# A change to a kernel

A Trainium2 kernel in Tile. Each change is traced through the code before it is run; then its result is given, and at the end why.

## The inputs

From the reference program:

~~~python
D_MODEL = 1024
BATCH = 1
SEQ = 256
DEPTH = 2
CTX_LEN = 256
GRID_W = 64
HEAD_DIM = 64
BRANCH_W = D_MODEL // 2
ATT_HEADS = BRANCH_W // HEAD_DIM
ATT_KV_HEADS = 2
ATT_GROUP = ATT_HEADS // ATT_KV_HEADS
WINDOW = 128
BLOCK = 128
ROPE_BASE = 10000.0
NEG_INF = -1e30
RWKV_HEADS = BRANCH_W // HEAD_DIM
RWKV_W = RWKV_HEADS * HEAD_DIM
W_LORA = 64
A_LORA = 64
G_LORA = 128
DECAY_SCALE = 0.606531
GN_EPS = 64e-5
S5_W = BRANCH_W
S5_GROUP_CH = 16
S5_GROUPS = S5_W // S5_GROUP_CH
S5_STATE = 64
D_FF = 2816
FFN_RES = 0.5
N_BRANCH = 3
N_MOD = 9
ALPHA = (2.0 * DEPTH) ** 0.25
BETA = (8.0 * DEPTH) ** -0.25
LN_EPS = 1e-6
ATT_Q = ATT_HEADS * HEAD_DIM
ATT_KV = ATT_KV_HEADS * HEAD_DIM
ATT_IN = ATT_Q + 2 * ATT_KV
RWKV_IN = 3 * RWKV_W + 2 * W_LORA + A_LORA + G_LORA
N_IN = ATT_IN + RWKV_IN + S5_W + N_BRANCH * D_MODEL
F32 = jnp.float32
kernel_name = 'hybrid_dit_gqa_rwkv7_s5_block'
~~~

The reference program's inputs, by name, type and shape:

~~~text
x: float32 [1, 256, 1024]
c: float32 [1, 1024]
ctx: float32 [1, 256, 1024]
c_ctx: float32 [1024]
w_ada: float32 [2, 1024, 9216]
b_ada: float32 [2, 9216]
ln_g: float32 [2, 3, 1024]
ln_b: float32 [2, 3, 1024]
ffn_w_in: float32 [2, 2, 1024, 5632]
ffn_w_out: float32 [2, 2, 2816, 1024]
w_in: float32 [2, 1024, 6208]
attn_sink: float32 [2, 8]
rwkv_mu: float32 [2, 1856]
rwkv_w0: float32 [2, 2, 512]
rwkv_w2: float32 [2, 2, 64, 512]
rwkv_a0: float32 [2, 512]
rwkv_a2: float32 [2, 64, 512]
rwkv_g2: float32 [2, 128, 512]
rwkv_k_k: float32 [2, 512]
rwkv_k_a: float32 [2, 512]
rwkv_r_k: float32 [2, 8, 64]
rwkv_gn_g: float32 [2, 512]
rwkv_gn_b: float32 [2, 512]
s5_a_re: float32 [2, 2, 32, 64]
s5_a_im: float32 [2, 2, 32, 64]
s5_log_step: float32 [2, 2, 32]
s5_b_re: float32 [2, 32, 64, 16]
s5_b_im: float32 [2, 32, 64, 16]
s5_c_re: float32 [2, 32, 16, 64]
s5_c_im: float32 [2, 32, 16, 64]
s5_d: float32 [2, 512]
s5_glu_w: float32 [2, 512, 512]
s5_glu_b: float32 [2, 512]
branch_proj: float32 [2, 3, 512, 1024]
w_out: float32 [2, 1024, 1024]
~~~

## The kernel

This version passes the check below. Parts that the changes do not touch are left out, as marked.

~~~python
import math
from contextlib import ExitStack, nullcontext
import numpy as np
import concourse.bass as bass
import concourse.tile as tile
from concourse import mybir
from concourse._compat import with_exitstack
F32 = mybir.dt.float32
F32R = mybir.dt.float32r
AF = mybir.ActivationFunctionType
ALU = mybir.AluOpType
PSUM = bass.MemoryType.PSUM
DRAM = bass.MemoryType.DRAM
D = 1024
SEQ = 256
DEPTH = 2
DFF = 2816
NF = DFF // 128
ALPHA = (2.0 * DEPTH) ** 0.25
FFN_RES = 0.5
# ... lines 21 to 32 stand in the diff
        self.uid = 0
# ... lines 34 to 45 stand in the diff
    def wide(self):
        return self.ps.tile([P, 2, 512], F32, name=self.n("pw"), tag="pw", bufs=self.nwide)
    def q(self, tag, bufs):
        return self.qp.tile([P, 512], F32, name=self.n(tag), tag=tag, bufs=bufs)
    def s(self, tag, bufs, dtype=F32):
        pool = self.ep if tag in EARLY else self.sp
        return pool.tile([P, 512], dtype, name=self.n(tag), tag=tag, bufs=bufs)
    def late(self, base, tag="late", bufs=12):
        return self.sp.tile([P, 512], F32, name=self.n(base), tag=tag, bufs=bufs)
    def load_x(self, src, after=None):
        nc, xt = self.nc, []
# ... lines 57 to 64 left out
    def n(self, base):
        self.uid += 1
        return f"{base}_{self.uid}"
    def slot(self, dtype=F32, base="s"):
        return self.sp.tile([P, 512], dtype, name=self.n(base), tag="s")
    def big(self, n, base):
        return self.sp.tile([P, n], F32, name=self.n(base), tag=base, bufs=1)
    def acc(self):
# ... lines 73 to 92 stand in the diff
        nc = self.nc
        with self.tc.issue_after(self.mm) if first and self.mm is not None else nullcontext():
            nc.tensor.matmul(ps, wh, xh, start=first, stop=False)
        nc.tensor.matmul(ps, wh, xl, start=False, stop=False)
# ... lines 97 to 99 left out
    def sum(self, ps, ws, xs):
        for i, (w, x) in enumerate(zip(ws, xs)):
            self.mm3(ps, *w, *x, i == 0, i == len(ws) - 1)
    def rsqrt(self, out, var, eps):
        nc = self.nc
        shape = list(out.shape)
# ... lines 106 to 110 left out
def ada(k, w_ada_l, b_ada_l, cond, groups, dst, rows_dram):
    nc = k.nc
    for chunks in groups:
# ... lines 114 to 135 stand in the diff
        pt = k.tmp()
        for i in range(4):
            nc.tensor.transpose(pt[:, i * P:i * P + m], rows[:m, i * P:(i + 1) * P], k.ident[:m, :m])
        for ci, ch in enumerate(chunks):
# ... lines 140 to 144 left out
    st = k.tp.tile([P, 2, 6], F32, name=k.n("bs"), tag="bs", bufs=4)
# ... lines 146 to 155 left out
class Modulate:
    def __init__(self, k, mods, shift, scale):
        self.k, self.mods, self.shift = k, mods, shift
# ... lines 159 to 161 left out
    def stream(self, s, xt):
        k, nc = self.k, self.k.nc
        nrm = []
        for t in xt:
            ag, r = ln_stats(k, t)
            nb = k.tp.tile([P, 1], F32, name=k.n("nb"), tag="nb", bufs=4)
            nc.vector.scalar_tensor_tensor(nb, ag[:, 0:1], -1.0, r, ALU.mult, ALU.mult)
            nt = [k.slot(base="nrm") for _ in range(2)]
# ... lines 170 to 175 stand in the diff
            for j in range(2):
# ... lines 177 to 185 stand in the diff
    for h in halves:
        t = k.late(base, *(("gate", 2) if base == "gate" else ()))
        k.nc.scalar.dma_start(t, src_row[h * 512:(h + 1) * 512].rearrange("(o n) -> o n", o=1).broadcast_to([P, 512]))
        out.append(t)
    return out
class Residual:
    def __init__(self, k, xt, gates, g_row, b_row, res):
        self.k, self.xt, self.res = k, xt, res
        self.gates = {(s, h): bcast_rows(k, gates[s], "gate", (h,))[0] for h in range(2) for s in range(len(gates))}
        self.g = bcast_rows(k, g_row, "g_bc")
        self.b = bcast_rows(k, b_row, "b_bc")
        self.st = {}
    def half(self, i, h, ps):
        k, nc = self.k, self.k.nc
        t = k.slot(base="rt")
        nc.vector.scalar_tensor_tensor(t, ps, self.res, self.gates[i // 2, h], ALU.mult, ALU.mult)
        x = self.xt[i][h]
        nc.vector.scalar_tensor_tensor(x, x, ALPHA, t, ALU.mult, ALU.add)
        if i not in self.st:
            self.st[i] = k.tp.tile([P, 2, 6], F32, name=k.n("rbs"), tag="rbs", bufs=6)
        nc.vector.bn_stats(self.st[i][:, h, :], x)
    def finish(self, i):
        k, nc = self.k, self.k.nc
        ag, r = ln_aggr(k, self.st[i])
        for h in range(2):
# ... lines 211 to 275 stand in the diff
C = 64
NCH = 8
PF = dict(mu=0, w0=15, a0=23, kk=27, ka=31, rk=35, gg=39, gb=43, d=47, gl=51)
NPF = 55
def load_pf(k, l, a):
    nc = k.nc
    rows = k.tp.tile([NPF, P], F32, name=k.n("pfr"), tag="pfr", bufs=1)
# ... lines 283 to 291 left out
    pt = k.tmp()
    nc.tensor.transpose(pt[:, :NPF], rows, k.ident[:NPF, :NPF])
    pf = k.tp.tile([P, NPF + 19], F32, name=k.n("pf"), tag="pf", bufs=2)
    nc.vector.tensor_copy(pf[:, :NPF], pt[:, :NPF])
    nc.vector.tensor_scalar(pf[:, NPF:NPF + 15], pf[:, 0:15], 0.5, None, ALU.mult)
# ... lines 297 to 302 stand in the diff
    ws = k.columns(w, c)
    ps = k.acc()
    for kk in range(8):
        k.mm3(ps[:, :tok], *ws[kk], uh[kk][:, :tok], ul[kk][:, :tok], kk == 0, kk == 7)
# ... lines 307 to 320 stand in the diff
    return o
class Rwkv:
    def __init__(self, k, l, a, u, w_in, pf, ctx_out):
        self.k, self.l, self.a, self.u, self.w, self.pf, self.ctx_out = k, l, a, u, w_in, pf, ctx_out
# ... lines 325 to 339 stand in the diff
        return self.pf[:, c:c + 1]
    def prep(self, p, res):
        k, nc, pf, tok, ns = self.k, self.k.nc, self.pf, self.tok, self.ns
        cs = slice(p * P, (p + 1) * P)
# ... lines 344 to 357 stand in the diff
        sq = k.s("tm", 2)
        nc.scalar.activation(sq, kk, AF.Square)
        ss = k.tmp()
        nc.tensor.matmul(ss, k.ones_bd, sq, start=True, stop=True)
        nc.scalar.activation(sq, ss, AF.Sqrt, bias=k.eps12)
# ... lines 363 to 367 left out
        nc.scalar.activation(av, pa, AF.Sigmoid, bias=self.col("a0", p))
# ... lines 369 to 379 left out
        AR, BK = [], []
        pc = k.tp.tile([P, 2, NCH], F32, name=k.n("pc"), tag="pc", bufs=2)
        ch = lambda ap: ap.rearrange("p (n c) -> p n c", c=C)
# ... lines 383 to 422 left out
    def front(self, pr):
        k, nc = self.k, self.k.nc
        AR, BK = pr["AR"], pr["BK"]
        G = [[k.sp.tile([P, 8, 128], F32, name=k.n("G"), tag="G", bufs=8) for _ in range(2)] for _ in range(2)]
        Gv = lambda u, h: G[u // 8][h][:, u % 8]
        for st in range(2):
# ... lines 429 to 441 left out
        for st in range(2):
# ... lines 443 to 468 left out
        pr.update(G=Gv, X0=X0)
        for _ in range(4):
            yield 2
    def back(self, pr):
        k, nc = self.k, self.k.nc
        BK, Gv, X0 = pr["BK"], pr["G"], pr["X0"]
        BT, Z = [], []
        for st in range(2):
# ... lines 477 to 516 left out
        mb = lambda m: m[:, None, :].broadcast_to([P, 8, C])
# ... lines 518 to 552 left out
    def chain(self, pr):
        k, nc = self.k, self.k.nc
        AR, G = pr["AR"], pr["G"]
        o = pr["o"] = k.s("o", 1)
        S = None
        for st in range(2):
            out = st == 1 or self.ctx_out
            for n in range(4):
                Z = pr["Z"][2 * st + n // 2].rearrange("p (n d h c) -> p n d h c", n=2, d=2, h=2)[:, n % 2]
                BT = lambda d, h: pr["BT"][st][h][:, (2 * n + d) * C:(2 * n + d) * C + C]
                u0 = 8 * st + 2 * n
                py = k.tmp()
                for d in range(2):
# ... lines 566 to 575 stand in the diff
                pu = k.tmp()
# ... lines 577 to 598 left out
                    Sn = k.sp.tile([P, 128], F32, name=k.n("S"), tag="S", bufs=2)
# ... lines 600 to 627 left out
    def finish(self, pr):
        k, nc, p, n = self.k, self.k.nc, pr["p"], self.tok
        o = pr["o"]
        pm = k.tmp()
        nc.tensor.matmul(pm[:, :n], k.ones_bd, o[:, :n], start=True, stop=True)
        dv = k.s("tm", 2)
        nc.vector.scalar_tensor_tensor(dv[:, :n], pm[:, :n], -1.0 / 64, o[:, :n], ALU.mult, ALU.add)
        nc.scalar.activation(o[:, :n], dv[:, :n], AF.Square)
        pv = k.tmp()
        nc.tensor.matmul(pv[:, :n], k.ones_bd, o[:, :n], start=True, stop=True)
        nc.scalar.activation(o[:, :n], pv[:, :n], AF.Sqrt, bias=k.epsgn, scale=1.0 / 64)
        nc.vector.reciprocal(o[:, :n], o[:, :n])
        nc.vector.tensor_tensor(dv[:, :n], dv[:, :n], o[:, :n], ALU.mult)
        nc.vector.tensor_scalar(dv[:, :n], dv[:, :n], self.col("gg", p), self.col("gb", p), ALU.mult, ALU.add)
        nc.gpsimd.tensor_tensor(dv[:, :n], dv[:, :n], pr["bonus"][:, :n], ALU.add)
        lg = k.sp.tile([P, P], F32, name=k.n("lg"), tag="lg", bufs=1)
        nc.sync.dma_start(lg, self.a["rwkv_g2"][self.l][:, p * P:(p + 1) * P])
        pg = k.tmp()
        nc.tensor.matmul(pg[:, :n], lg, self.glo[:, :n], start=True, stop=True)
        nc.vector.tensor_tensor(dv[:, :n], dv[:, :n], pg[:, :n], ALU.mult)
# ... lines 648 to 654 stand in the diff
            yield from both(self.back(pr[p]), self.prep(p + 1, pr[p + 1]))
            yield from both(self.chain(pr[p]), self.front(pr[p + 1]))
            self.finish(pr[p])
            yield
        yield from both(self.back(pr[2]), self.prep(3, pr[3]))
    def last(self):
        pr = self.pr
        yield from both(self.chain(pr[2]), self.front(pr[3]))
        self.finish(pr[2])
        yield from self.back(pr[3])
# ... lines 665 to 670 stand in the diff
        yield c
    yield from b
def split_slot(k, v, n=512):
    nc = k.nc
    hi, lo = k.uslot(), k.uslot()
# ... lines 676 to 722 left out
    V = k.nc.vector
# ... lines 724 to 735 left out
def s5_tables(k, l, a, res):
    nc = k.nc
    tab = k.dp.tile([P, 32, 5, 128], F32, name=k.n("s5tab"), tag=f"s5tab{l}")
    slot = k.late
    half = lambda base: k.late(base)[:, :256]
    nat = slot("s5n")
    n6 = nat.rearrange("p (x c) -> p x c", c=64)
    are, aim, mag, th, t1, t2, lr, li = (n6[:64, i] for i in range(8))
    nat2 = slot("s5m")
    m6 = nat2.rearrange("p (x c) -> p x c", c=64)
    sn, cs, cr, ci, den = (m6[:64, i] for i in range(5))
# ... lines 747 to 750 left out
    V, G = nc.vector, nc.gpsimd
# ... lines 752 to 785 left out
    pt = k.tmp()
# ... lines 787 to 792 left out
    sc = slot("s5s")
# ... lines 794 to 798 left out
    lo = 1
# ... lines 800 to 810 left out
    for x, src in enumerate((pr, pi)):
# ... lines 812 to 819 left out
    Br, Bi, br, bi, t = (slot("s5b") for _ in range(5))
    v3 = lambda x: x.rearrange("p (g c) -> p g c", c=16)
    for x, src in ((Br, "s5_b_re"), (Bi, "s5_b_im")):
# ... lines 823 to 826 left out
    CT = []
    for src in ("s5_c_re", "s5_c_im"):
# ... lines 829 to 832 left out
        pt = k.tmp()
# ... lines 834 to 837 left out
        CT.append(v3(ct))
    ed = k.dp.tile([32, 16, 240], F32, name=k.n("s5ed"), tag="s5ed")
    def twice(x, g):
# ... lines 841 to 855 stand in the diff
        V.tensor_tensor(v4(wo[1]), tb(oq[1]), cb(CT[0]), ALU.mult)
        V.tensor_tensor(v4(t2), tb(oq[0]), cb(CT[1]), ALU.mult)
# ... lines 858 to 904 stand in the diff
    res.update(tab=tab, last=last)
    yield
class S5:
# ... lines 908 to 911 left out
    def put_u(self, q, ps):
        k, nc = self.k, self.k.nc
        s = k.q("st", 2)
        nc.scalar.copy(s.rearrange("p (t j) -> p t j", t=8), ps.rearrange("p (j t) -> p t j", t=8))
        nc.sync.dma_start(self.ud[:, q * 128:q * 128 + 128, :].rearrange("t p j -> p t j"), s.rearrange("p (t j) -> p t j", t=8))
# ... lines 917 to 925 left out
        for blk in range(4):
# ... lines 927 to 941 left out
        k, V, x4 = self.k, self.k.nc.vector, self.x4
# ... lines 943 to 952 left out
        for blk in range(4):
# ... lines 954 to 965 left out
        for blk in range(4):
# ... lines 967 to 1029 left out
    row, col = (t // 64).astype(np.float32), (t % 64).astype(np.float32)
    pos = np.where((d % 64 < 32)[:, None], row[None, :], col[None, :]).astype(np.float32)
    ang = (pos * inv[d % 16][:, None]).astype(np.float32)
    q, kk = np.arange(128)[:, None], np.arange(128)[None, :]
# ... lines 1034 to 1036 left out
class Attention:
    def __init__(self, k, l, a, zd, acst, ctx_out):
        self.k, self.l, self.a, self.zd, self.acst, self.ctx_out = k, l, a, zd, acst, ctx_out
        self.yd = k.dp.tile([512, 512], F32, name=k.n("atty"), tag=f"atty{l}")
    def load(self, i, n=512):
        t = self.k.q("attz", 4)
        self.k.nc.sync.dma_start(t[:, :n], self.zd[i * P:(i + 1) * P, :n])
        return t
# ... lines 1045 to 1053 left out
    def run(self):
        k, nc, ctx_out, l, a = self.k, self.k.nc, self.ctx_out, self.l, self.a
# ... lines 1056 to 1079 left out
        for p in range(4):
# ... lines 1081 to 1117 left out
                yield 1 + 4 * nb / 4
            y = k.q("ay", 2)
# ... lines 1120 to 1141 stand in the diff
    def load(self, yd):
        k = self.k
        for p in range(4):
            t = k.q("yu", 3)
            k.nc.sync.dma_start(t[:, :self.tok], yd[p * P:(p + 1) * P, :self.tok])
            yield t
    def branch(self, b, y):
        k, nc, tok = self.k, self.k.nc, self.tok
        parts = []
# ... lines 1151 to 1153 left out
        first = not self.m
        for f in range(8):
# ... lines 1156 to 1163 left out
            if first:
                self.m.append(k.uslot(F32, "m"))
                nc.vector.tensor_tensor(self.m[f][:, :tok], sg[:, :tok], ps[:, :tok], ALU.mult)
            else:
# ... lines 1168 to 1174 stand in the diff
    w_in = a["w_in"][l]
    zd = k.dp.tile([768, 512], F32, name=k.n("zatt"), tag=f"zatt{l}")
    gd = k.dp.tile([24, P, 512], F32, name=k.n("gates"), tag=f"gates{l}")
    s5 = S5(k, l)
    att = Attention(k, l, a, zd, acst, ctx_out)
# ... lines 1180 to 1205 stand in the diff
        for c in att.run():
            next(st, None)
            next(st, None)
            yield c
        yield from st
        yield from s5.read(tab)
    def project():
        yield from mg.branch(0, mg.load(att.yd))
        ge = s5.gelu(pf)
        yield
# ... lines 1216 to 1240 stand in the diff
        parts = []
        for t in mg.m:
            hi, lo = (k.sp.tile([P, 512], F32R, name=k.n("mp"), tag="mp", bufs=16) for _ in range(2))
            nc.scalar.copy(hi[:, :tok], t[:, :tok])
            nc.gpsimd.tensor_tensor(lo[:, :tok], t[:, :tok], hi.bitcast(F32)[:, :tok], ALU.subtract)
            parts.append((hi, lo))
        gates_ = [mrows[s, 5 * D:6 * D] for s in range(ns)]
        xt = k.load_x(src)
# ... lines 1249 to 1263 stand in the diff
            nc.gpsimd.memset(z, 0.0)
            for t in k.sysr:
                nc.scalar.dma_start(t.rearrange("x s u t -> (x s) (u t)"), z)
        k.l8 = [k.cp.tile([P, 2, 2, 32], F32, name=f"l8_{i}", tag=f"l8_{i}") for i in range(DEPTH)]
        cond = k.cp.tile([P, 8, 32], F32, name="cond", tag="cond")
# ... lines 1269 to 1273 left out
        mods = [k.cp.tile([P, 2, 72], F32, name=f"mods{i}", tag=f"mods{i}") for i in range(DEPTH)]
        mrows = [k.dp.tile([2, 9 * D], F32, name=f"mrows{i}", tag=f"mrows{i}") for i in range(DEPTH)]
        xd = k.dp.tile([4, P, D], F32, name="xd", tag="xd")
        k.pf = [None] * DEPTH
        tabs = [None] * DEPTH
        def ada_all(l, groups):
            return ada(k, a["w_ada"][l], a["b_ada"][l], cond, groups, mods[l], mrows[l])
# ... lines 1281 to 1287 stand in the diff
            for i in range(2):
                for h in range(2):
                    nc.sync.dma_start(xd[2 * s + i][:, h * 512:h * 512 + 512], x[i][h])
        u = None
# ... lines 1292 to 1306 stand in the diff
                ag = ada_all(0, [B_, C_, D_, E_]) if l == 0 else iter(())
                def side(f):
                    next(tg, None)
                    next(ag, None)
                    next(ag, None)
                def before(l=l):
# ... lines 1313 to 1316 left out
                    tabs[l] = res["tab"]
                    with tc.issue_after(getattr(res["last"], "ins", res["last"])):
                        return k.load_x(xdram if l else xin)
# ... lines 1320 to 1334 stand in the diff
                    next(ag, None)
                def before(l=l):
                    for _ in ag:
                        pass
                    return k.load_x(src)
                def close(s, x, l=l):
# ... lines 1341 to 1355 stand in the diff
        's5_d', 's5_glu_w', 's5_glu_b', 'branch_proj', 'w_out']
# ... lines 1357 to 1369 left out
    for name, parts in (("cst", rwkv_consts()), ("acst", att_consts())):
        arr = np.concatenate([np.asarray(p, np.float32) for _, p in parts], 1)
        tables.append((put(name, arr), [(n, p.shape[1]) for n, p in parts]))
# ... lines 1373 to 1377 left out
~~~

## The check

Each version is built for the chip and then run in the instruction-level simulator with its race detector on. The run must end, and the outputs must be finite and agree with the reference within bounds. A version can fail by a data race, a semaphore race, a deadlock, NaN or inf, wrong values, a read of memory that it has not written, or a refusal by the build. The simulator fills memory that was never written with NaN and refuses most reads of bytes that still belong to an earlier tile. Tile gives a tile its slot at its first write; tiles of one tag take their slots in the order in which the code first writes them, while other ready work may be reordered; a deadlock over slots is found when the kernel is built.

## Change 1, to the kernel above

~~~diff
--- before.py
+++ after.py
@@ -21,12 +21,15 @@
 LN_EPS = 1e-6
 P = 128
 HIGH = 300
+WB, NWA = (3, 3, 3), 5
+HELD, NFIRST, AHEAD = 8, 5, 600
 EARLY = ("AR", "BK", "bo", "v", "tm", "glo")
 class Ctx:
     def __init__(self, ctx, tc):
         self.tc, self.nc = tc, tc.nc
         nc = self.nc
         self.cp = ctx.enter_context(tc.tile_pool(name="consts", bufs=1))
+        self.wp = self.pool(ctx, "w")
         self.up = ctx.enter_context(tc.tile_pool(name="u", bufs=16))
         self.tp = ctx.enter_context(tc.tile_pool(name="tiny", bufs=2))
         self.dp = ctx.enter_context(tc.tile_pool(name="dram", bufs=1, space=DRAM))
@@ -34,12 +37,13 @@
         self.mm = None
     def pool(self, es, name, bufs=1):
         return es.enter_context(self.tc.tile_pool(name=name, bufs=bufs, reuse_waits="tile"))
-    def weights(self, es, name, bufs, width=1024):
-        self.wp, self.wb, self.wn = self.pool(es, f"w_{name}"), bufs, width
-    def pools(self, es, name, slots, wbufs, nacc, width=1024):
-        self.psum(es, name, nacc)
+    def pools(self, es, name, slots, wbufs=None):
         self.sp = self.pool(es, f"s_{name}", slots)
-        self.weights(es, name, wbufs, width)
+        self.more_weights(es, name, wbufs)
+    def more_weights(self, es, name, bufs):
+        self.wps, self.wi = [(self.wp, WB)], 0
+        if bufs:
+            self.wps.append((self.pool(es, f"w_{name}"), bufs))
     def psum(self, es, name, nacc, nwide=0):
         self.ps = es.enter_context(self.tc.tile_pool(name=f"ps_{name}", bufs=3, space=PSUM, reuse_waits="tile"))
         self.nacc, self.nwide, self.ntmp = nacc, nwide, 8 - nacc - 2 * nwide
@@ -73,20 +77,24 @@
         return self.ps.tile([P, 512], F32, name=self.n("acc"), tag="acc", bufs=self.nacc)
     def tmp(self):
         return self.ps.tile([P, 512], F32, name=self.n("pt"), tag="pt", bufs=self.ntmp)
-    def split_w(self, src):
+    def split_w(self, src, ahead=0, held=False):
+        with self.tc.high_priority(offset=ahead) if ahead else nullcontext():
+            return self.split(src, ahead and self.wi % 2, held)
+    def split(self, src, aside, held):
         nc = self.nc
-        k, n = src.shape[1:]
-        raw, hi, lo = (self.wp.tile([P, self.wn], dt, name=self.n(tag), tag=tag, bufs=b)
-                       for tag, dt, b in zip(("wr", "wh", "wl"), (F32, F32R, F32R), self.wb))
-        nc.sync.dma_start(raw.rearrange("p (k n) -> p k n", k=k), src)
+        pool, bufs = self.wps[self.wi % len(self.wps)]
+        self.wi += 1
+        raw, hi, lo = (self.slot(dt, tag) if held and tag != "wr" else pool.tile([P, 512], dt, name=self.n(tag), tag=tag, bufs=b)
+                       for tag, dt, b in zip(("wr", "wh", "wl"), (F32, F32R, F32R), bufs))
+        nc.sync.dma_start(raw.rearrange("p (k n) -> p k n", k=src.shape[1]), src)
         nc.scalar.copy(hi, raw)
-        nc.vector.tensor_tensor(lo, raw, hi.bitcast(F32), ALU.subtract)
+        (nc.gpsimd if aside else nc.vector).tensor_tensor(lo, raw, hi.bitcast(F32), ALU.subtract)
         return hi, lo
-    def columns(self, w, c, n=P):
+    def columns(self, w, c, n=P, ahead=0):
         v = w.rearrange("(k p) n -> p k n", p=P)
-        out, step = [], self.wn // n
+        out, step = [], 512 // n
         for k0 in range(0, v.shape[1], step):
-            hi, lo = self.split_w(v[:, k0:k0 + step, c:c + n])
+            hi, lo = self.split_w(v[:, k0:k0 + step, c:c + n], ahead)
             out += [(hi[:, i * n:i * n + n], lo[:, i * n:i * n + n]) for i in range(step)]
         return out
     def mm3(self, ps, wh, wl, xh, xl, first, last):
@@ -114,22 +122,18 @@
         ps = k.tmp()
         n = len(chunks)
         m = 32 * n
-        bt = k.wp.tile([P, 512], F32, name=k.n("mb"), tag="mb", bufs=1)
+        bt = k.sp.tile([P, 512], F32, name=k.n("mb"), tag="mb", bufs=1)
         for ci, ch in enumerate(chunks):
             nc.sync.dma_start(bt[32 * ci:32 * ci + 32, :],
                               b_ada_l[ch * 512:(ch + 1) * 512].rearrange("(o n) -> o n", o=1).broadcast_to([32, 512]))
         for kk in range(8):
-            ws = []
-            for ci in range(0, n, 2):
-                w = k.wp.tile([P, 1024], F32, name=k.n("wa"), tag="wa", bufs=k.wb[3])
-                nc.sync.dma_start(w, w_ada_l[kk * P:(kk + 1) * P, chunks[ci] * 512:chunks[ci] * 512 + 1024])
-                ws.append(w)
-            for ci in range(n):
-                nc.tensor.matmul(ps[32 * ci:32 * ci + 32, :], cond[:, kk, :], ws[ci // 2][:, ci % 2 * 512:ci % 2 * 512 + 512],
-                                 start=(kk == 0), stop=(kk == 7))
+            for ci, ch in enumerate(chunks):
+                w = k.sp.tile([P, 512], F32, name=k.n("wa"), tag="wa", bufs=NWA)
+                nc.sync.dma_start(w, w_ada_l[kk * P:(kk + 1) * P, ch * 512:ch * 512 + 512])
+                nc.tensor.matmul(ps[32 * ci:32 * ci + 32, :], cond[:, kk, :], w, start=(kk == 0), stop=(kk == 7))
             if kk < 7:
                 yield
-        rows = k.wp.tile([P, 512], F32, name=k.n("mrow"), tag="mrow", bufs=1)
+        rows = bt
         nc.vector.tensor_tensor(rows[:m], ps[:m], bt[:m], ALU.add)
         for ci, ch in enumerate(chunks):
             nc.sync.dma_start(rows_dram[:, ch * 512:(ch + 1) * 512], rows[32 * ci:32 * ci + 2, :])
@@ -170,6 +174,9 @@
             for h in range(2):
                 nc.scalar.activation(nt[h], t[h], AF.Identity, bias=nb, scale=r)
             nrm.append(nt)
+        return lambda: self.features(s, nrm)
+    def features(self, s, nrm):
+        k, nc = self.k, self.k.nc
         sl = slice(s * 256, s * 256 + 256)
         for f in range(8):
             pt = k.tmp()
@@ -177,9 +184,12 @@
                 nc.tensor.transpose(pt[:, j * P:(j + 1) * P], nrm[j][f // 4][:, (f % 4) * P:(f % 4 + 1) * P], k.ident)
             hi, lo = self.u[0][f][:, sl], self.u[1][f][:, sl]
             sc, sh = self.sc1[:, s, f:f + 1], self.mods[:, s, self.shift * 8 + f:self.shift * 8 + f + 1]
-            v = k.sp.tile([P, 256], F32, name=k.n("v"), tag="v", bufs=3)
+            v = k.sp.tile([P, 256], F32, name=k.n("v"), tag="v", bufs=2)
             nc.scalar.activation(hi, pt[:, :256], AF.Identity, bias=sh, scale=sc)
-            nc.vector.tensor_scalar(v, pt[:, :256], sc, sh, ALU.mult, ALU.add)
+            if f % 2:
+                nc.scalar.activation(v, pt[:, :256], AF.Identity, bias=sh, scale=sc)
+            else:
+                nc.vector.tensor_scalar(v, pt[:, :256], sc, sh, ALU.mult, ALU.add)
             nc.gpsimd.tensor_tensor(lo, v, hi.bitcast(F32), ALU.subtract)
 def bcast_rows(k, src_row, base, halves=(0, 1)):
     out = []
@@ -211,65 +221,81 @@
             x = self.xt[i][h]
             nc.vector.scalar_tensor_tensor(x, x, ag[:, 0:1], self.g[h], ALU.subtract, ALU.mult)
             nc.vector.scalar_tensor_tensor(x, x, r, self.b[h], ALU.mult, ALU.add)
-def ffn(k, side, before, mods, mrows, base, w1, w2, g_row, b_row, u, close, nstream=2):
+def first_sums(k, w, cols, u, nstream, then):
+    k.more_weights(None, None, None)
+    sums = [k.acc() for _ in cols]
+    for c, ps in zip(cols, sums):
+        k.sum(ps[:, :256], k.columns(w, c, ahead=AHEAD), [(h[:, :256], l[:, :256]) for h, l in zip(*u)])
+    if then:
+        with k.tc.issue_after(k.mm):
+            then()
+    return sums
+def other_sums(k, w, cols, u, sums):
+    for c, ps in zip(cols, sums):
+        k.sum(ps[:, 256:], k.columns(w, c), [(h[:, 256:], l[:, 256:]) for h, l in zip(*u)])
+        yield ps
+FFN_COLS = [part * DFF + f * P for f in range(NF) for part in range(2)]
+def ffn(k, first, side, before, mods, mrows, base, w1, w2, g_row, b_row, u, close, nstream=2):
     nc = k.nc
     ntok = 256 * nstream
-    uh, ul = u
-    hh, hl = [], []
-    for f in range(NF):
-        ws, pss = [k.columns(w1, part * DFF + f * P) for part in range(2)], [k.acc() for _ in range(2)]
-        for sl in [slice(256 * s, 256 * s + 256) for s in range(nstream)] if f == 0 else [slice(0, ntok)]:
-            for part in range(2):
-                k.sum(pss[part][:, sl], ws[part], [(h[:, sl], l[:, sl]) for h, l in zip(uh, ul)])
+    hh, hl, sums = [], [], {}
+    def elementwise(f):
+        g, v = (sums.pop(2 * f + part) for part in range(2))
         sg = k.slot(base="sg")
-        nc.scalar.activation(sg[:, :ntok], pss[0][:, :ntok], AF.Silu)
-        nc.vector.tensor_tensor(sg[:, :ntok], sg[:, :ntok], pss[1][:, :ntok], ALU.mult)
+        nc.scalar.activation(sg[:, :ntok], g[:, :ntok], AF.Silu)
+        nc.vector.tensor_tensor(sg[:, :ntok], sg[:, :ntok], v[:, :ntok], ALU.mult)
         h_hi, h_lo = k.slot(F32R, "hh"), k.slot(F32R, "hl")
         nc.scalar.copy(h_hi[:, :ntok], sg[:, :ntok])
         nc.gpsimd.tensor_tensor(h_lo[:, :ntok], sg[:, :ntok], h_hi.bitcast(F32)[:, :ntok], ALU.subtract)
         hh.append(h_hi)
         hl.append(h_lo)
         side(f)
+    ready = other_sums(k, w1, FFN_COLS, u, first) if nstream > 1 else iter(first)
+    for i, c in enumerate(FFN_COLS):
+        sums[i] = next(ready) if i < len(first) else drain(gemm_T(k, u, w1, c, ntok))
+        if i % 2:
+            elementwise(i // 2)
     xt = before()
     gates = [mrows[s, (base + 2) * D:(base + 3) * D] for s in range(nstream)]
     r = Residual(k, xt, gates, g_row, b_row, FFN_RES)
-    down(k, r, hh, hl, w2, nstream, close)
-def down(k, r, hh, hl, w, nstream, close):
+    return down(k, r, hh, hl, w2, nstream, close, HELD)
+def down(k, r, hh, hl, w, nstream, close, nheld):
     nc = k.nc
     wv = w.rearrange("(f p) n -> p f n", p=P)
     nf, nt = len(hh), 2 * nstream
-    for half in range(2):
-        accs = [k.acc() for _ in range(nt)]
-        step = k.wn // 512
-        tiles = [(f, min(step, nf - f)) for f in range(0, nf, step)]
-        def products(ws, f0, n, i):
-            tk = slice(i * P, (i + 1) * P)
-            for j in range(n):
-                f, sl = f0 + j, slice(j * 512, j * 512 + 512)
-                wh, wl = ws[0][:, sl], ws[1][:, sl]
-                nc.tensor.matmul(accs[i], hh[f][:, tk], wh, start=f == 0, stop=False)
-                nc.tensor.matmul(accs[i], hh[f][:, tk], wl, start=False, stop=False)
-                nc.tensor.matmul(accs[i], hl[f][:, tk], wh, start=False, stop=f == nf - 1)
-        load = lambda f, n: k.split_w(wv[:, f:f + n, half * 512:half * 512 + 512])
-        ntail = k.wb[1] if half and nstream > 1 else 0
-        for t in tiles[:len(tiles) - ntail]:
-            ws = load(*t)
-            for i in range(nt):
-                products(ws, *t, i)
-        if not half:
-            for i in range(nt):
-                r.half(i, half, accs[i])
-            continue
-        tail = [(load(*t), *t) for t in tiles[len(tiles) - ntail:]]
-        for s in range(nstream):
-            for i in (2 * s, 2 * s + 1):
-                for t in tail:
-                    products(*t, i)
-            for i in (2 * s, 2 * s + 1):
-                r.half(i, half, accs[i])
-            for i in (2 * s, 2 * s + 1):
-                r.finish(i)
-            close(s, r.xt[2 * s:2 * s + 2])
+    accs, count = {}, {}
+    def products(ws, h, f, tiles):
+        for i in tiles:
+            n = count[i, h] = count.get((i, h), 0) + 1
+            if n == 1:
+                accs[i, h] = k.acc()
+            tk, ps = slice(i * P, (i + 1) * P), accs[i, h]
+            nc.tensor.matmul(ps, hh[f][:, tk], ws[0], start=n == 1, stop=False)
+            nc.tensor.matmul(ps, hh[f][:, tk], ws[1], start=False, stop=False)
+            nc.tensor.matmul(ps, hl[f][:, tk], ws[0], start=False, stop=n == nf)
+        for i in tiles:
+            if count[i, h] == nf:
+                r.half(i, h, accs[i, h])
+    nkept = len(k.wps) * min(b[1] for _, b in k.wps)
+    todo = [(h, f) for h in range(2) for f in range(nf)]
+    ntail = min(nkept + nheld, 2 * nf)
+    tail = []
+    for j, (h, f) in enumerate(todo):
+        left = len(todo) - j
+        ws = k.split_w(wv[:, f:f + 1, h * 512:h * 512 + 512], 0 if left > ntail else AHEAD, nkept < left <= ntail)
+        if left > ntail:
+            products(ws, h, f, range(nt))
+        else:
+            tail.append((ws, h, f))
+    for i in range(nt):
+        for t in tail:
+            products(*t, (i,))
+        r.finish(i)
+        if i % 2:
+            then = close(i // 2, r.xt[i - 1:i + 1])
+            if then and i < nt - 1:
+                then()
+    return then
 ATT_IN = 768
 DECAY = 0.606531
 GN_EPS = 64e-5
@@ -297,6 +323,12 @@
     nc.vector.tensor_scalar(pf[:, 0:15], pf[:, 0:15], -1.0, 1.0, ALU.mult, ALU.add)
     nc.vector.tensor_scalar(pf[:, NPF + 15:NPF + 19], pf[:, PF["ka"]:PF["ka"] + 4], -1.0, 1.0, ALU.mult, ALU.add)
     return pf
+def drain(g):
+    while True:
+        try:
+            next(g)
+        except StopIteration as e:
+            return e.value
 def gemm_T(k, u, w, c, tok=512):
     nc = k.nc
     uh, ul = u
@@ -307,14 +339,14 @@
         if kk % 2 and kk < 7:
             yield tok / 400
     return ps
-def shift_mix(k, ps, pf, row, ns=2, tag=None):
+def shift_mix(k, ps, pf, row, ns=2):
     nc = k.nc
     zm = k.qp.tile([P, 2, 258], F32, name=k.n("zm"), tag="zm", bufs=1)
     nc.gpsimd.memset(zm[:, :, 0:1], 0.0)
     nc.gpsimd.memset(zm[:, :, 257:258], 0.0)
     p2 = ps.rearrange("p (s t) -> p s t", s=2)[:, :ns]
     nc.scalar.activation(zm[:, :ns, 1:257], p2, AF.Copy, scale=pf[:, NPF + row:NPF + row + 1])
-    o = (k.s if tag[0] in ("v", "glo") else k.q)(*tag)
+    o = k.q("st", 2)
     o2 = o.rearrange("p (s t) -> p s t", s=2)[:, :ns]
     nc.vector.scalar_tensor_tensor(o2, p2, pf[:, row:row + 1], zm[:, :ns, 0:256], ALU.mult, ALU.add)
     nc.gpsimd.tensor_tensor(o2, o2, zm[:, :ns, 2:258], ALU.add)
@@ -325,15 +357,26 @@
         self.ns = 1 + ctx_out
         self.tok = 256 * self.ns
         self.yd = k.dp.tile([512, 512], F32, name=k.n("rwy"), tag=f"rwy{l}")
+        self.zd = k.dp.tile([15, P, 512], F32, name=k.n("rwz"), tag=f"rwz{l}")
+    def columns(self):
+        k, nc = self.k, self.k.nc
+        for i in (12, 13, 14, 4, 0, 8, 5, 1, 9, 6, 2, 10, 7, 3, 11):
+            ns = self.ns if i < 4 or i == 14 else 2
+            c = ATT_IN + (i * P if i < 14 else 1728)
+            ps = yield from gemm_T(k, self.u, self.w, c, 256 * ns)
+            o = shift_mix(k, ps, self.pf, i, ns)
+            nc.sync.dma_start(self.zd[i, :, :256 * ns], o[:, :256 * ns])
+            yield End(ns / 1.6)
+    def mixed(self, i, tag, bufs, ns=2):
+        k = self.k
+        t = (k.s if tag in ("v", "glo") else k.q)(tag, bufs)
+        k.nc.sync.dma_start(t[:, :256 * ns], self.zd[i, :, :256 * ns])
+        return t
     def common(self):
-        k, nc, u, pf, tok = self.k, self.k.nc, self.u, self.pf, self.tok
-        ps = yield from gemm_T(k, u, self.w, ATT_IN + 1536)
-        self.wlo = shift_mix(k, ps, pf, 12, tag=("lo", 2))
+        nc, tok = self.k.nc, self.tok
+        self.wlo, self.alo = self.mixed(12, "lo", 2), self.mixed(13, "lo", 2)
+        self.glo = self.mixed(14, "glo", 1, self.ns)
         nc.scalar.activation(self.wlo, self.wlo, AF.Tanh)
-        ps = yield from gemm_T(k, u, self.w, ATT_IN + 1664)
-        self.alo = shift_mix(k, ps, pf, 13, tag=("lo", 2))
-        ps = yield from gemm_T(k, u, self.w, ATT_IN + 1728, tok)
-        self.glo = shift_mix(k, ps, pf, 14, self.ns, tag=("glo", 1))
         nc.scalar.activation(self.glo[:, :tok], self.glo[:, :tok], AF.Sigmoid)
     def col(self, name, i):
         c = PF[name] + i
@@ -344,14 +387,7 @@
         lw = k.qp.tile([P, 2, P], F32, name=k.n("lw"), tag="lw", bufs=2)
         nc.sync.dma_start(lw[:, 0], self.a["rwkv_w2"][self.l].rearrange("d r c -> (d r) c")[:, cs])
         nc.sync.dma_start(lw[:64, 1], self.a["rwkv_a2"][self.l][:, cs])
-        zk = yield from gemm_T(k, self.u, self.w, ATT_IN + 512 + p * P)
-        kx = shift_mix(k, zk, pf, 4 + p, tag=("z", 2))
-        yield
-        zr = yield from gemm_T(k, self.u, self.w, ATT_IN + p * P, tok)
-        r = shift_mix(k, zr, pf, p, ns, tag=("z", 2))
-        yield
-        zv = yield from gemm_T(k, self.u, self.w, ATT_IN + 1024 + p * P)
-        v = shift_mix(k, zv, pf, 8 + p, tag=("v", 2))
+        kx, r, v = self.mixed(4 + p, "z", 2), self.mixed(p, "z", 2, ns), self.mixed(8 + p, "v", 2)
         yield
         kk = k.q("kk", 2)
         nc.vector.tensor_scalar(kk, kx, self.col("kk", p), None, ALU.mult)
@@ -566,10 +602,10 @@
                     for h in range(2):
                         rows, opp = slice(64 * h, 64 * h + 64), slice(64 - 64 * h, 128 - 64 * h)
                         o_ = py[opp, d * C:(d + 1) * C]
+                        nc.tensor.matmul(o_, G(u0 + d, h)[rows, 0:64], Z[rows, d, h], start=True, stop=S is None)
                         if S is not None:
                             nc.tensor.matmul(o_, AR[d][st][rows, n * 128:n * 128 + C], S[rows, d * C:(d + 1) * C],
-                                             start=True, stop=False)
-                        nc.tensor.matmul(o_, G(u0 + d, h)[rows, 0:64], Z[rows, d, h], start=S is None, stop=True)
+                                             start=False, stop=True)
                 yield 1.5
                 Y = k.sp.tile([P, 128], F32, name=k.n("Y"), tag="Y", bufs=2)
                 nc.scalar.copy(Y, py[:, :128])
@@ -648,7 +684,7 @@
         nc.sync.dma_start(self.yd[p * P:(p + 1) * P, :n], dv[:, :n])
     def first(self):
         pr = self.pr = [{} for _ in range(4)]
-        yield from self.common()
+        self.common()
         yield from self.prep(0, pr[0])
         yield from self.front(pr[0])
         for p in range(2):
@@ -665,6 +701,9 @@
         yield from self.chain(pr[3])
         self.finish(pr[3])
         yield
+def seq(*gs):
+    for g in gs:
+        yield from g
 def both(a, b):
     for c in a:
         next(b, None)
@@ -841,15 +880,15 @@
         lhs = k.tp.tile([P, 2, 16], F32, name=k.n("s5l"), tag="l", bufs=6)
         G.tensor_copy(lhs, v3(x)[:, g:g + 1].broadcast_to([P, 2, 16]))
         return lhs.rearrange("p x c -> p (x c)")
-    for blk in range(16):
-        g0 = blk * 2
+    sh = [P, 2, 8, 16]
+    v4 = lambda x: x.rearrange("p (g t c) -> p g t c", t=8, c=16)
+    halves = lambda t: (t[:, :256], t[:, 256:])
+    def state_out(g0):
         gs = slice(g0, g0 + 2)
-        sh = [P, 2, 8, 16]
-        v4 = lambda x: x.rearrange("p (g t c) -> p g t c", t=8, c=16)
         tb = lambda q: q[:, :, gs].rearrange("p t g -> p g t")[:, :, :, None].broadcast_to(sh)
         cb = lambda c: c[:, gs, None, :].broadcast_to(sh)
-        wo = [half("s5wo") for _ in range(2)]
-        t1, t2 = half("s5t"), half("s5t")
+        wo = halves(k.late("s5wo"))
+        t1, t2 = halves(k.late("s5t"))
         V.tensor_tensor(v4(wo[0]), tb(oq[0]), cb(CT[0]), ALU.mult)
         V.tensor_tensor(v4(t1), tb(oq[1]), cb(CT[1]), ALU.mult)
         G.tensor_tensor(wo[0], wo[0], t1, ALU.subtract)
@@ -858,47 +897,55 @@
         V.scalar_tensor_tensor(wo[1], wo[1], -1.0, t2, ALU.mult, ALU.subtract)
         for x in range(2):
             nc.sync.dma_start(tab[:, gs, 3 + x, :], wo[x].rearrange("p (g c) -> p g c", g=2))
-        nci = k.tp.tile([P, 2, 16], F32, name=k.n("nci"), tag="l", bufs=6)
-        V.tensor_scalar(nci, CT[1][:, gs], -1.0, None, ALU.mult)
-        pf_, pb_ = k.tmp(), k.tmp()
-        for gi in range(2):
-            g = g0 + gi
-            q = slice(32 * gi, 32 * gi + 32)
-            for x, bx in enumerate((br, bi)):
-                lhs = twice(bx, g)
-                w = v4(wo[x])[:, gi]
-                st = dict(start=(x == 0), stop=(x == 1), skip_group_check=True)
-                nc.tensor.matmul(pf_[q, 0:112], lhs[0:64], w[0:64, 0:7], **st)
-                nc.tensor.matmul(pb_[q, 0:112], lhs[64:128], w[64:128, 1:8], **st)
-        pz = k.tmp()
-        for gi in range(2):
-            g = g0 + gi
-            q = slice(32 * gi, 32 * gi + 32)
-            for x, bx in enumerate((br, bi)):
-                nc.tensor.matmul(pz[q, 0:16], twice(bx, g), (CT[0][:, g] if x == 0 else nci[:, gi]), start=(x == 0), stop=(x == 1))
-        e = half("s5e")
-        nc.scalar.copy(e[:64, 0:112], pb_[:64, 0:112])
-        nc.scalar.copy(e[:64, 112:128], pz[:64, 0:16])
-        nc.scalar.copy(e[:64, 128:240], pf_[:64, 0:112])
-        for gi in range(2):
-            nc.scalar.dma_start(ed[g0 + gi], e[32 * gi:32 * gi + 16, :240])
-        ws = [half("s5wi") for _ in range(2)]
+        return wo
+    def state_in(g0):
+        gs = slice(g0, g0 + 2)
+        tb = lambda q: q[:, :, gs].rearrange("p t g -> p g t")[:, :, :, None].broadcast_to(sh)
         bb = lambda x: v3(x)[:, gs, None, :].broadcast_to(sh)
-        t1, t2 = half("s5t"), half("s5t")
+        wt = k.late("s5wi")
+        ws = halves(wt)
+        t1, t2 = halves(k.late("s5t"))
         V.tensor_tensor(v4(ws[0]), tb(wq[0]), bb(br), ALU.mult)
         V.tensor_tensor(v4(t1), tb(wq[1]), bb(bi), ALU.mult)
         G.tensor_tensor(ws[0], ws[0], t1, ALU.subtract)
         V.tensor_tensor(v4(ws[1]), tb(wq[0]), bb(bi), ALU.mult)
         V.tensor_tensor(v4(t2), tb(wq[1]), bb(br), ALU.mult)
         G.tensor_tensor(ws[1], ws[1], t2, ALU.add)
+        return wt
+    def convolution(g0, wo):
+        nci = k.tp.tile([P, 2, 16], F32, name=k.n("nci"), tag="l", bufs=6)
+        V.tensor_scalar(nci, CT[1][:, g0:g0 + 2], -1.0, None, ALU.mult)
+        pf_, pb_, pz = k.tmp(), k.tmp(), k.tmp()
+        for gi in range(2):
+            q = slice(32 * gi, 32 * gi + 32)
+            for x, bx in enumerate((br, bi)):
+                lhs = twice(bx, g0 + gi)
+                w = v4(wo[x])[:, gi]
+                st = dict(start=(x == 0), stop=(x == 1), skip_group_check=True)
+                nc.tensor.matmul(pf_[q, 0:112], lhs[0:64], w[0:64, 0:7], **st)
+                nc.tensor.matmul(pb_[q, 0:112], lhs[64:128], w[64:128, 1:8], **st)
+                nc.tensor.matmul(pz[q, 0:16], lhs, (CT[0][:, g0 + gi] if x == 0 else nci[:, gi]), **st)
+        e = k.late("s5e")
+        nc.scalar.copy(e[:64, 0:112], pb_[:64, 0:112])
+        nc.scalar.copy(e[:64, 112:128], pz[:64, 0:16])
+        nc.scalar.copy(e[:64, 128:240], pf_[:64, 0:112])
+        for gi in range(2):
+            nc.scalar.dma_start(ed[g0 + gi], e[32 * gi:32 * gi + 16, :240])
+    def transposed(g0, ws):
         pt = k.tmp()
+        for i in range(4):
+            nc.tensor.transpose(pt[:, i * 128:i * 128 + 128], ws[:, i * 128:i * 128 + 128], k.ident)
+        nc.scalar.copy(ws, pt)
         for x in range(2):
-            for gi in range(2):
-                nc.tensor.transpose(pt[:, (2 * x + gi) * 128:(2 * x + gi) * 128 + 128], ws[x][:, gi * 128:gi * 128 + 128], k.ident)
-        for x in range(2):
-            wi = half("s5wt")
-            nc.scalar.copy(wi, pt[:, x * 256:x * 256 + 256])
-            nc.sync.dma_start(tab[:, gs, 1 + x, :], wi.rearrange("p (g c) -> p g c", g=2))
+            nc.sync.dma_start(tab[:, g0:g0 + 2, 1 + x, :], ws[:, x * 256:x * 256 + 256].rearrange("p (g c) -> p g c", g=2))
+    done = None
+    for g0 in range(0, 34, 2):
+        now = (state_out(g0), state_in(g0)) if g0 < 32 else None
+        if done:
+            with k.tc.issue_after(k.mm):
+                convolution(g0 - 2, done[0])
+                transposed(g0 - 2, done[1])
+        done = now
         yield
     for t in range(8):
         last = nc.sync.dma_start(tab[16 * t:16 * t + 16, :, 0, :], ed[:, :, (7 - t) * 16:(7 - t) * 16 + 128].rearrange("g c x -> c g x"))
@@ -1120,22 +1167,21 @@
             nc.vector.tensor_copy(y[:, :nq * P], py[:, :nq * P])
             nc.sync.dma_start(self.yd[p * P:(p + 1) * P, :nq * P], y[:, :nq * P])
             yield
+class End(float):
+    pass
 def weave(k, main, filler, ratio, drain=True, ahead=HIGH):
-    due = 0.0
+    due, f = 0.0, End()
     while True:
         with k.tc.high_priority(offset=ahead):
             c = next(main, StopIteration)
         if c is StopIteration:
             break
         due += ratio * (1.0 if c is None else c)
-        while due > 0:
-            c = next(filler, StopIteration)
-            if c is StopIteration:
-                break
-            due -= 1.0 if c is None else c
-    if drain:
-        for _ in filler:
-            pass
+        while due > 0 and f is not StopIteration:
+            f = next(filler, StopIteration)
+            due -= 1.0 if f is None or f is StopIteration else f
+    while f is not StopIteration and (drain or not isinstance(f, End)):
+        f = next(filler, StopIteration)
 class Merge:
     def __init__(self, k, l, a, gd, tok):
         self.k, self.l, self.a, self.gd, self.tok, self.m = k, l, a, gd, tok, []
@@ -1168,7 +1214,8 @@
                 nc.vector.tensor_tensor(sg[:, :tok], sg[:, :tok], ps[:, :tok], ALU.mult)
                 nc.gpsimd.tensor_tensor(self.m[f][:, :tok], self.m[f][:, :tok], sg[:, :tok], ALU.add)
             yield
-def mixer(k, l, a, u, src, mods, mrows, acst, tab, ctx_out, spill):
+MIX_COLS = [2624 + q * P for q in range(4)] + [i * P for i in (4, 5, 0, 1, 2, 3)]
+def mixer(k, first, l, a, u, src, mods, mrows, acst, tab, ctx_out, spill):
     nc, tc = k.nc, k.tc
     ns = 1 + ctx_out
     tok = 256 * ns
@@ -1180,26 +1227,23 @@
     mg = Merge(k, l, a, gd, tok)
     pf = k.pf[l]
     def columns():
-        ws, ps = k.columns(w_in, 2624), k.acc()
-        for sl in (slice(0, 256), slice(256, 512)):
-            k.sum(ps[:, sl], ws, [(h[:, sl], l_[:, sl]) for h, l_ in zip(*u)])
-        s5.put_u(0, ps)
-        yield 5
-        for q in range(1, 4):
-            s5.put_u(q, (yield from gemm_T(k, u, w_in, 2624 + q * P)))
-        for i in (4, 5, 0, 1, 2, 3):
-            n = tok if i < 4 else 512
-            ps = yield from gemm_T(k, u, w_in, i * P, n)
+        ready = other_sums(k, w_in, MIX_COLS, u, first)
+        for i, c in enumerate(MIX_COLS):
+            n = tok if c < 512 else 512
+            ps = next(ready) if i < len(first) else drain(gemm_T(k, u, w_in, c, n))
+            if i < 4:
+                s5.put_u(i, ps)
+                continue
             t = k.q("st", 2)
             nc.vector.tensor_copy(t[:, :n], ps[:, :n])
-            nc.sync.dma_start(zd[i * P:(i + 1) * P, :n], t[:, :n])
+            nc.sync.dma_start(zd[c:c + P, :n], t[:, :n])
     def gates():
         for i in range(24):
             ps = yield from gemm_T(k, u, w_in, 3136 + i * P, tok)
             t = k.q("st", 2)
             nc.scalar.activation(t[:, :tok], ps[:, :tok], AF.Sigmoid)
             nc.sync.dma_start(gd[i, :, :tok], t[:, :tok])
-            yield tok / 400
+            yield End(tok / 400)
     def local():
         yield from s5.drive(tab)
         st = s5.states()
@@ -1216,25 +1260,29 @@
         yield from mg.branch(2, s5.glu(a, pf, ge, tok))
     gt = gates()
     with ExitStack() as es:
-        k.weights(es, f"mix{l}", (3, 3, 3), 512)
+        k.more_weights(es, f"mix{l}", None)
         with ExitStack() as e2:
+            k.sp, k.qp = k.pool(e2, f"s5{l}"), k.pool(e2, f"att{l}")
+            columns()
+            k.sums.close()
             k.psum(e2, f"mixa{l}", 2, 2)
-            k.sp, k.qp = k.pool(e2, f"s5{l}"), k.pool(e2, f"att{l}")
-            for _ in columns():
+            rw = Rwkv(k, l, a, u, w_in, pf, ctx_out)
+            rc = rw.columns()
+            weave(k, local(), seq(rc, gt), W0[l], False)
+            for _ in rc:
                 pass
-            weave(k, local(), gt, W0[l], False)
         with ExitStack() as e2:
             k.psum(e2, f"mixr{l}", 2)
             k.sp, k.ep = k.pool(e2, f"rwl{l}"), k.pool(e2, f"rwe{l}")
-            rw = Rwkv(k, l, a, u, w_in, pf, ctx_out)
             with ExitStack() as e3:
                 k.qp = k.pool(e3, f"prep{l}")
                 weave(k, rw.first(), gt, W1[l])
             with ExitStack() as e3:
                 k.qp = k.pool(e3, f"proj{l}")
                 weave(k, rw.last(), project(), W2[l])
+    k.psum(k.sums, f"mixb{l}", 5)
     with ExitStack() as es:
-        k.pools(es, f"mixb{l}", 18, (3, 3, 3), 4, 512)
+        k.pools(es, f"mixb{l}", 22, (3, 3, 3))
         k.qp = k.pool(es, f"mrg{l}")
         for _ in mg.branch(1, mg.load(rw.yd)):
             pass
@@ -1249,15 +1297,17 @@
         r = Residual(k, xt, gates_, a["ln_g"][l, 1], a["ln_b"][l, 1], 1.0)
         md = Modulate(k, mods, 6, 7)
         def close(s, x):
-            md.stream(s, x)
             spill(s, x)
-        down(k, r, [p[0] for p in parts], [p[1] for p in parts], a["w_out"][l], ns, close)
-        return md.u
+            return md.stream(s, x)
+        then = down(k, r, [p[0] for p in parts], [p[1] for p in parts], a["w_out"][l], ns, close, 2)
+        return md.u, first_sums(k, a["ffn_w_in"][l, 1], FFN_COLS[:NFIRST], md.u, ns, then if ns > 1 else then())
 W0, W1, W2 = (0.5, 0.5), (0.3, 0.3), (1.0, 1.0)
 def full(tc, cst, acst, a, out):
     nc = tc.nc
     with ExitStack() as ctx:
         k = Ctx(ctx, tc)
+        k.sums = ctx.enter_context(ExitStack())
+        k.psum(k.sums, "ffa0", 5)
         setup_consts(k, cst[0], cst[1])
         with tc.tile_pool(name="zero", bufs=1, reuse_waits="tile") as zp:
             z = zp.tile([P, 2048], F32, name="zero", tag="zero")
@@ -1281,7 +1331,7 @@
         def feats(l):
             k.pf[l] = load_pf(k, l, a)
         A_, B_, C_, D_, E_ = [0, 1, 2, 3], [4, 5, 6, 7], [8, 9, 10, 11], [12, 13, 14, 15], [16, 17]
-        FB, FW = ((2, 2, 2, 3), (3, 3, 3, 0)), 1024
+        FB = ((2, 2, 2), (3, 3, 3))
         xin = [a["x"][0, 0:P], a["x"][0, P:2 * P], a["ctx"][0, 0:P], a["ctx"][0, P:2 * P]]
         xdram = [xd[i] for i in range(4)]
         def spill(s, x):
@@ -1292,15 +1342,15 @@
         for l in range(DEPTH):
             ctx_out = l < DEPTH - 1
             with ExitStack() as es:
-                k.pools(es, f"ffa{l}", 46, FB[l], 5, FW)
+                k.pools(es, f"ffa{l}", 46, FB[l])
                 if l == 0:
                     xt = k.load_x(xin)
                     for _ in ada_all(0, [A_]):
                         pass
                     md = Modulate(k, mods[l], 0, 1)
                     for s in range(2):
-                        md.stream(s, xt[2 * s:2 * s + 2])
-                    u = md.u
+                        md.stream(s, xt[2 * s:2 * s + 2])()
+                    u, first = md.u, []
                 feats(l)
                 res = {}
                 tg = s5_tables(k, l, a, res)
@@ -1320,15 +1370,16 @@
                 def close(s, x, l=l):
                     if s == 0:
                         close.md = Modulate(k, mods[l], 3, 4)
-                    close.md.stream(s, x)
                     if s == 0 or l < DEPTH - 1:
                         spill(s, x)
-                ffn(k, side, before, mods[l], mrows[l], 0, a["ffn_w_in"][l, 0], a["ffn_w_out"][l, 0], a["ln_g"][l, 0], a["ln_b"][l, 0], u, close)
+                    return close.md.stream(s, x)
+                then = ffn(k, first, side, before, mods[l], mrows[l], 0, a["ffn_w_in"][l, 0], a["ffn_w_out"][l, 0], a["ln_g"][l, 0], a["ln_b"][l, 0], u, close)
                 u = close.md.u
+                first = first_sums(k, a["w_in"][l], MIX_COLS[:NFIRST], u, 2, then)
             src = [xdram[i] if i < 2 or ctx_out else None for i in range(4)]
-            u = mixer(k, l, a, u, src, mods[l], mrows[l], acst, tabs[l], ctx_out, spill)
+            u, first = mixer(k, first, l, a, u, src, mods[l], mrows[l], acst, tabs[l], ctx_out, spill)
             with ExitStack() as es:
-                k.pools(es, f"ffb{l}", 46, FB[l], 5, FW)
+                k.pools(es, f"ffb{l}", 46, FB[l])
                 ag = ada_all(1, [A_, B_, C_, D_, E_]) if l == 0 else iter(())
                 def side(f):
                     next(ag, None)
@@ -1341,15 +1392,16 @@
                     if l < DEPTH - 1:
                         if s == 0:
                             close.md = Modulate(k, mods[l + 1], 0, 1)
-                        close.md.stream(s, x)
                         spill(s, x)
+                        return close.md.stream(s, x)
                     else:
                         for i in range(2):
                             for h in range(2):
                                 nc.sync.dma_start(out[i * P:(i + 1) * P, h * 512:h * 512 + 512], x[i][h])
-                ffn(k, side, before, mods[l], mrows[l], 6, a["ffn_w_in"][l, 1], a["ffn_w_out"][l, 1], a["ln_g"][l, 2], a["ln_b"][l, 2], u, close, 1 + ctx_out)
+                then = ffn(k, first, side, before, mods[l], mrows[l], 6, a["ffn_w_in"][l, 1], a["ffn_w_out"][l, 1], a["ln_g"][l, 2], a["ln_b"][l, 2], u, close, 1 + ctx_out)
                 if ctx_out:
                     u = close.md.u
+                    first = first_sums(k, a["ffn_w_in"][l + 1, 0], FFN_COLS[:NFIRST], u, 2, then)
 _INS = ['x', 'c', 'ctx', 'c_ctx', 'w_ada', 'b_ada', 'ln_g', 'ln_b', 'ffn_w_in', 'ffn_w_out', 'w_in', 'attn_sink',
         'rwkv_mu', 'rwkv_w0', 'rwkv_w2', 'rwkv_a0', 'rwkv_a2', 'rwkv_g2', 'rwkv_k_k', 'rwkv_k_a', 'rwkv_r_k',
         'rwkv_gn_g', 'rwkv_gn_b', 's5_a_re', 's5_a_im', 's5_log_step', 's5_b_re', 's5_b_im', 's5_c_re', 's5_c_im',
~~~

### Trace

1. The hunks in order.
 - Constants and `Ctx`: permanent weight pool `wp` (tags wr/wh/wl, 3 each, 2 KiB tiles), optional second pool in `wps`.
 - `split_w`/`columns`: 512 wide, alternating pools. Held hi/lo tiles come from tag "s".
 - `ada`: wa and mb move to `k.sp`, and `rows = bt`.
 - `Modulate`: `stream` returns a deferred `features`. v has 2 buffers.
 - `first_sums`, `other_sums`, `ffn`, `down`: 5 acc banks carried across phases, a tail by token tile.
 - `shift_mix`, `Rwkv`: columns go through the DRAM tile `rwz` [15, P, 512] and are reloaded by `mixed`.
 - `chain`: order of the py matmuls.
 - `seq`, `End`, `weave`: filler handling.
 - `s5_tables`: software pipelining, three tmp banks.
 - `mixer` and `full`: PSUM pool in `k.sums`, new `first` and `then` arguments.

2. Weight slots in `down`. For FB[0], `nkept = 2 * min(3, 2) = 4` and `ntail = 12`, so the tail is half 1, f = 10..21. Eight tiles are held, taking 16 "s" slots. hh/hl of f = 0..9 are free by then (20 slots), plus 2 spare, against 16. For FB[1], nkept is 6 and ntail 14. The tail starts at f = 8, 18 slots are free, 16 are held and 2 are left. Two of the four nrm tiles of stream 0 then wait for releases from the products of i = 3. Those matmuls use accs that already exist and need no nrm, so they may go ahead. No cycle appears.

3. Mixer `down`: nf = 8, nkept 6, nheld 2, ntail 8. The tail is exactly half 1, so `r.half(i, 0)` comes before every half 1 use and the two "gate" buffers turn over in order.

4. PSUM sums. `first_sums` writes columns 0:256 of five acc tiles, and `other_sums` later starts a group at 256:512 of each. The Trainium skill's PSUM page says a first matmul clears the bits of the bank and not its data. The first group is complete by then, so its sums survive. In `ffn` accs 0 and 1 are consumed by `elementwise(0)` at i = 1, before i = 5 asks for a sixth tile. This closes.

5. Deferred features. With nt = 4, i = 1 calls `then()` and i = 3 returns it. `first_sums` reads only u[:, :256], which stream 0 wrote, and runs `then()` before `other_sums` reads 256:. With ns = 1 the argument `then if ns > 1 else then()` writes u before the sums. The last layer's `close` returns None and its `then` is never used. Every u half that is read has a writer.

6. `chain`. G·Z now has `start=True` and AR·S follows with `start=False`. For d = 0 and d = 1 the columns differ while the quadrants are shared. Could d = 1's start clear d = 0's bits too early? In code order d = 0 ends its group first, and two TensorE instructions on one bank keep queue order under the framework. The two h values write opposite partition halves, so different row tiles never share a bank × quadrant. The order holds.

7. `s5_tables`. pf_, pb_ and pz take three tmp banks while `ada` may hold one of the 3 (8 - 5). pz then waits for the ada sum, pf_ or pb_. The remaining pf_/pb_ matmuls and the ada matmuls do not read pz and can be issued meanwhile. The late-slot total depends on omitted lines and is not formed.

8. Space. ffa0: sp = 92 + 24 + 4 + 2 + 10 + 2 = 134 KiB, weights 12 + 18, total 164 KiB. The old layout was 123 + 24 + 12 + 2 + 2 = 163 KiB. Growth is 1 KiB; the constants are left out, so no limit sum can be made.

9. `Rwkv.columns`. For i = 13, c = 768 + 1664. For i = 14, c = 768 + 1728. r, k and v rows are i = 0..3, 4..7, 8..11, as `mixed(p)`, `mixed(4 + p)` and `mixed(8 + p)` read them. `common()` has no yield left, so the plain call executes. The mapping is right provided all 15 columns are emitted. What guarantees that?

10. In `mixer`:
 `rc = rw.columns()`
 `weave(k, local(), seq(rc, gt), W0[l], False)`
 `for _ in rc: pass`
 and `seq` is `for g in gs: yield from g`. With drain False, `weave` leaves when `f` is an `End`, so the `seq` generator is normally suspended inside `yield from rc` or `yield from gt`. The only reference to the `seq` object is the argument. When `weave` returns it is destroyed, and Python closes a suspended generator at that point. A close during `yield from` is passed to the subgenerator. So whichever of `rc` or `gt` was current is closed as well.

11. Case A, suspended in rc. After, say, column 7 the local phase ends and rc is closed. `for _ in rc` finds a finished generator and emits nothing. Rows of `rwz` such as 2, 10, 7, 3 and 11 get no `nc.sync.dma_start(self.zd[i, ...])`. `prep` then executes `k.nc.sync.dma_start(t[:, :256 * ns], self.zd[i, :, :256 * ns])` on bytes nobody wrote.

12. Case B, suspended in gt. rc is complete but gt is closed. The next `weave(k, rw.first(), gt, W1[l])` gets StopIteration at its first `next`, so its drain emits no gate. The remaining rows of `gd` are never written, and `Merge` takes `gd` as its gates. Its reading lines are left out.

13. Could the filler be exhausted, so that nothing is suspended? One full-width column costs 3 × 1.28 + 1.25 ≈ 5.1, so fifteen cost about 76. The 24 gates at 3 × 1.28 + 1.28 = 5.12 cost about 123 for l = 0. The total is near 199. At ratio 0.5 the local phase would have to yield about 400 units. The visible attention yields are at most `1 + 4 * nb / 4`, a few units each over four p. The trip counts are partly left out, but the explicit finishing loop and the later weaves with gt both presuppose leftover work. Exhaustion is unlikely. For l = 1 the gates are half as dear, which still leaves about 135 units to cover.

14. The old call passed gt itself while the caller kept the name `gt`, so leaving `weave` closed nothing. The new wrapper is the difference. Keeping `rc` and `gt` referenced by name does not protect them from a forwarded close.

15. Ranking. The closed generator acts while the program is traced, so it is the same on every schedule. It drops DRAM writes whose readers remain. The slot waits of steps 2 and 7 are only possible trouble and resolve by reordering. The first expected failure is a load of never-written rows of `rwz` (or of `gd`), whose NaN fill would otherwise spread to the outputs. The forecast is a read of unwritten memory.

Verdict before the run: it reads memory that it has not written, or goes out of bounds (chance of passing: 10 in 100).

### Result

The version produced NaN or inf.

~~~text
NonfiniteError: rwz_1257_5459 has 65536 nan elements, 100%
~~~

## Trying a fix

Steps 10 and 11 found it, case A: `rc` closed through `seq`. The 65536 elements of `rwz_1257_5459` are one 128 × 512 row, wholly NaN, so never stored. The repair tried lets `seq` end without closing its parts, which also covers `gt` in step 12.

~~~diff
--- before.py
+++ after.py
@@ -704,5 +704,6 @@
 def seq(*gs):
     for g in gs:
-        yield from g
+        for c in g:
+            yield c
 def both(a, b):
     for c in a:
~~~

A plain loop does not forward the close, and `rc` and `gt` stay alive by name in `mixer`, so `for _ in rc` emits the columns left over and all 15 rows of `rwz` get a store. `End` values still pass through unchanged. The added columns reuse tags `zm`, `st` and `acc` in code order, so a slot deadlock is unlikely. The main risk is a later race or wrong value that the early NaN hid. Chance of passing: 77 in 100.

The patched version passed the check.

The run bears out the cause: with `seq` looping plainly, the NaN is gone and the later phases also pass; the patched version was not run on a chip. The patch cures the fault, since the missing stores now exist, and adds no ordering of its own. It gives up nothing of the change: `rc` and `gt` still run as one filler. No printed place shows the same slip, because the other wrappers are run to their end.

## Why change 1 failed

The deciding rule is Python's: discarding a suspended generator closes it, and `yield from` hands that close to the generator it delegates to, while a `for` loop only drops its reference. Before the change `weave` was given `gt` itself, which `mixer` still held by name, so stopping early closed nothing.

The simulator's NaN fill exposes the fault. The program itself lacks the DMAs, so a chip would compute with whatever those DRAM rows held (not run).

The trace in hindsight. The forecast named the right fault, a read of rows that were never written, but the check reported it under NaN or inf and not under the unwritten-read class of the verdict. Step 10 decided it, and step 11 follows it to the unwritten rows.

Step 13 has a false number: "still leaves about 135 units to cover" for l = 1. There `ns` is 1 for i < 4 and i = 14, so five columns cost 3 × 0.64 + 0.625 = 2.545 each and ten cost 5.09 each, about 63.6 in all. The gates cost 24 × 2.56 = 61.4. The total is about 125.

Step 13 also judged exhaustion "unlikely" with trip counts left out. The message settles that doubt and shows step 11's case in the reported layer. In that case `seq` had not yet reached `gt`, so that layer's gates were not lost as step 12 describes. The patched version avoids step 12's case too, since its loop forwards no close to `gt`.

To carry over. When a change wraps a generator that is used again later in a temporary `yield from` chain, check who still references the wrapper when its consumer stops early, since discarding it closes the inner generator and drops the instructions not yet emitted.
